# A change to a kernel

A Trainium2 kernel in raw Bass. Each change is traced through the code before it is run; then its result is given, and at the end why.

## The inputs

From the reference program:

~~~python
D_MODEL = 1024
BATCH = 1
SEQ = 512
DEPTH = 1
CHUNK = 64
QBLK = 128
ATT_HEADS = 16
ATT_HEAD_DIM = 64
ATT_WIDTH = ATT_HEADS * ATT_HEAD_DIM
POOL_WINDOWS = (2, 4, 8, 16)
POOL_GROUPS = len(POOL_WINDOWS)
POOL_WIDTH = D_MODEL
POOL_GROUP_DIM = POOL_WIDTH // POOL_GROUPS
SSM_EXPAND = 2
SSM_INNER = SSM_EXPAND * D_MODEL
SSM_HEAD_DIM = 64
SSM_HEADS = SSM_INNER // SSM_HEAD_DIM
SSM_GROUPS = 4
SSM_HEADS_PER_GROUP = SSM_HEADS // SSM_GROUPS
SSM_STATE = 128
SSM_CONV = 4
SSM_CONV_DIM = SSM_INNER + 2 * SSM_GROUPS * SSM_STATE
N_BRANCHES = 3
N_EXPERTS = 16
N_EXPERT_GROUPS = 4
EXPERTS_PER_GROUP = N_EXPERTS // N_EXPERT_GROUPS
TOP_K = 2
EXPERT_DFF = 512
MOE_BLOCK = 256
DEEPNORM_ALPHA = (2 * DEPTH) ** 0.25
DEEPNORM_BETA = (8 * DEPTH) ** -0.25
LN_EPS = 1e-5
RMS_EPS = 1e-6
IN_SPLITS = (ATT_WIDTH, ATT_WIDTH, ATT_WIDTH, ATT_HEADS, POOL_WIDTH,
             SSM_INNER, SSM_CONV_DIM, SSM_HEADS, N_BRANCHES * D_MODEL)
IN_WIDTH = sum(IN_SPLITS)
DEPTH_2 = 2
def setup_inputs(seed=0):
    out = dict(first_inputs(seed))
    for name, value in second_inputs(seed + 1).items():
        if name != "x":
            out[name + "_2"] = value
    return out
def setup_inputs(seed=0):
    import zlib
    import numpy as np
    out = dict(_drawn_inputs(seed))
    spreads = {}
    factors = {'b_forget': 44.68,
     'pool_scale': 3.384,
     'conv_b': 8.0,
     'd_skip': 6.687,
     'ssm_norm_w': 3.836,
     'b_ada': 2.943,
     'ln_ffn_b': 2.697,
     'mla_q_norm_2': 8.0,
     'mla_kv_norm_2': 8.0,
     'ssm_log_dt_2': 61.976,
     'ssm_a_re_2': 64.0,
     'ssm_a_im_2': 55.736,
     'ssm_b_re_2': 64.0,
     'ssm_b_im_2': 64.0,
     'ssm_c_re_2': 64.0,
     'ssm_c_im_2': 64.0,
     'ssm_b_glu_2': 64.0,
     'mlp_b1_2': 8.0,
     'mlp_b2_2': 6.092,
     'mod_mix_b_2': 8.0,
     'mod_ffn_b_2': 5.072,
     'ln_mix_b_2': 3.735,
     'ln_ffn_b_2': 3.889}
    for name, (base, spread) in spreads.items():
        noise = np.random.default_rng([zlib.crc32(name.encode()), seed]).standard_normal(out[name].shape)
        drawn = base * np.exp(spread * noise) if base else spread * noise
        out[name] = __import__('jax').numpy.asarray(drawn.astype(out[name].dtype))
    for name, factor in factors.items():
        out[name] = (out[name] * factor).astype(out[name].dtype)
    return out
~~~

## The kernel

This version passes the check below. Parts that the changes do not touch are left out, as marked.

~~~python
from contextlib import ExitStack, contextmanager
import math
import concourse.bass as bass
from concourse import mybir
F32 = mybir.dt.float32
I32 = mybir.dt.int32
F32R = mybir.dt.float32r
ALU = mybir.AluOpType
ACT = mybir.ActivationFunctionType
AX = mybir.AxisListType
P = 128
D = 1024
KD = D // P
T = 512
TB = T // P
# ... lines 16 to 38 left out
NE, EG, DFF = 16, 4, 512
# ... lines 40 to 43 left out
ALPHA_1 = 2 ** 0.25
# ... lines 45 to 54 left out
ALIGN = 512
# ... lines 56 to 72 left out
    at, places = 0, {}
# ... lines 74 to 76 left out
        places[name] = (at, rows)
# ... lines 78 to 80 left out
    def __init__(self, eng, sem, base=0):
        self.eng, self.sem, self.base, self.n = eng, sem, base, 0
# ... lines 83 to 94 left out
        self.nc, self.stack, self.ins = nc, stack, ins
# ... lines 96 to 104 left out
        self.ps = stack.enter_context(nc.psum_tensor("banks", [P, 8, 512], F32))
    def sb(self, name, shape, dt=F32, stack=None):
        row = 4 * math.prod(shape[1:])
        return (stack or self.stack).enter_context(self.nc.sbuf_tensor(name, shape, dt, align_bytes=ALIGN if row >= ALIGN else 32))
    @contextmanager
    def stage(self, name, *sems, primed=()):
        with ExitStack() as stack:
            s = {x: stack.enter_context(self.nc.semaphore(f"{name}_{x}")) for x in sems}
            self.primed = [(s[x], primed.count(x)) for x in dict.fromkeys(primed)]
            with self.nc.Block() as block:
                yield block, s, lambda n, shape, dt=F32: self.sb(f"{name}_{n}", shape, dt, stack)
            self.finished = list(s.values())
# ... lines 117 to 122 left out
    places, groups = vector_places()
    k.places = places
    k.ident = k.sb("ident", [P, P])
    k.ones = k.sb("ones", [P, P])
    k.future_mask = k.sb("future_mask", [P, P])
    k.past_cap = k.sb("past_cap", [P, P])
    k.cols = k.sb("cols", [P, groups * P])
# ... lines 130 to 132 left out
    k.mod = k.sb("mod", [P, 48 + 4 * 24])
# ... lines 134 to 136 left out
    k.col = lambda name, j=0: k.cols[:, places[name][0] + j:places[name][0] + j + 1]
FIRST_ROWS = ("c", "b_ada", "pool_scale", "conv_b", "ssm_norm_w", "ln_mix_g", "ln_mix_b")
def opening_stage(k, plain, xt, xn, qkv):
    ps, places, w_in, w_ada = k.ps, k.places, k.ins["w_in"][0], k.ins["w_ada"][0]
    groups = vector_places()[1]
    rows_of = {"conv_w": "k (j p) -> (k j) p", "ssm_a_re_2": "(two j) s -> j two s", "ssm_a_im_2": "(two j) s -> j two s"}
# ... lines 143 to 371 left out
                dve.tensor_scalar(xt[:, b, :], xt[:, b, :], mean[:, b:b + 1], rstd[:, b:b + 1], ALU.add, ALU.mult).then_inc(s["scaled"], 1)
# ... lines 373 to 390 left out
    for j, first in enumerate((Q0, K0, V0)):
# ... lines 392 to 401 left out
    ps = k.ps
# ... lines 403 to 406 left out
        def _(sp):
            k.clear(sp)
            ahead(sp)
        @block.tensor
        def _(pe):
            for c in range(KD):
                pe.wait_ge(s["sq_done"], c + 1)
                mm = pe.matmul(ps[:, 1, :], k.ones[:], sq[:, c, :], start=(c == 0), stop=(c == KD - 1))
            mm.then_inc(s["var_done"], 1)
# ... lines 416 to 422 left out
                dve.tensor_tensor(xc[:, c, :], xc[:, c, :], rstd[:], ALU.mult).then_inc(s["scaled"], 1)
# ... lines 424 to 440 left out
def columns(w, first, n=STRIP):
# ... lines 442 to 446 left out
        self.high_done, self.low_done, self.half_used = (stack.enter_context(k.nc.semaphore(f"half_{x}")) for x in ("high", "low", "used"))
        w_in, o = k.ins["w_in"][0], D // HALF
        gate = lambda branch: [columns(w_in, GATE0 + branch * D + n * HALF, HALF) for n in range(o)]
        rows = lambda w, first: [columns(w[first:first + D, :], n * HALF, HALF) for n in range(o)]
        self.sources, self.first = [], {}
# ... lines 452 to 462 left out
    def load(self, sp, n):
        if n >= 4:
            sp.wait_ge(self.low_done, n - 3)
        sp.dma_start(raw_half(self.k, n), self.sources[n]).then_inc(self.raw_loaded[n % 4], 16)
# ... lines 467 to 476 left out
        for kk in range(KD):
# ... lines 478 to 497 left out
    def __init__(self, k, s, sb, parts=None):
        self.k, self.s = k, s
        self.parts = sb("w_parts", [P, 2, 2, KD, HALF], F32R) if parts is None else parts
# ... lines 501 to 503 left out
    def load(self, sp, n, src, base=0):
        if n >= 4:
            sp.wait_ge(self.s["low_done"], 1 + base + n - 3)
        elif not isinstance(base, int):
            sp.wait_ge(self.s["low_done"], 1 + base)
        sp.dma_start(self.raw(n), src).then_inc(self.s[f"raw_loaded{n % 4}"], 16)
# ... lines 510 to 535 left out
    def __init__(self, k, block, s, sb, w, x=None, then=None, x_parts=None, ahead=None, parts=None):
        super().__init__(k, s, sb, parts)
        self.x = x
        self.x_parts = k.hp if x is None else x_parts if x_parts is not None else sb("x_parts", [P, 2, KD, T], F32R)
# ... lines 540 to 551 left out
        def _(pe):
            for n in range(self.HALVES):
                self.products(pe, n, self.x_parts, [k.ps[:, n * HT + f, :] for f in range(HT)], arriving=(n == 0 and x is not None))
            if then:
                then(pe)
    def scalar(self, act, epilogue=None):
        for kk in range(KD):
# ... lines 559 to 568 left out
        for kk in range(KD):
# ... lines 570 to 581 left out
    ps, n_units = k.ps, len(units)
# ... lines 583 to 615 left out
        step = Steps(dve, s["soft_step"], 2 * base)
# ... lines 617 to 659 left out
    ps, w_in = k.ps, k.ins["w_in"][0]
# ... lines 661 to 672 left out
        f_v, f_e, f_ln, ones, neg_f = (scratch[0:HEADS, j, :] for j in (0, 1, 2, 3, 7))
# ... lines 674 to 942 left out
        def _(pool):
            pool.wait_ge(s["mod_copied"], pairs)
            for j, bias in enumerate(("mod_mix_b_2", "mod_ffn_b_2")):
                at, b = 48 + 48 * j, k.places[bias][0]
                pool.tensor_tensor(k.mod[:, at:at + 48], k.mod[:, at:at + 48], k.cols[:, b:b + 48], ALU.add).then_inc(s["mod_out"], 1)
            pool.wait_ge(s["mod_out"], 2)
            for first in range(48 + KD, 48 + 96, 3 * KD):
                pool.tensor_scalar(k.mod[:, first:first + 2 * KD], k.mod[:, first:first + 2 * KD], 1.0, None, ALU.add).then_inc(s["mod_out"], 1)
# ... lines 951 to 956 left out
        tiles += ahead[:4] + [("gate", i, f) for f in range(KG)] + ahead[4:]
# ... lines 958 to 966 left out
    def __init__(self):
        self.at = 0
# ... lines 969 to 975 left out
    ps = k.ps
# ... lines 977 to 982 left out
    gates = [t for t in range(TILES) if tiles[t][0] == "gate"]
# ... lines 984 to 999 left out
        at = (RAWS + 2) * KD * P
# ... lines 1001 to 1009 left out
        room = plain[:, 0].rearrange("p v k n -> p (v k n)")
# ... lines 1011 to 1016 left out
        dt, acs, e, t1, t2, ones = (xbc[1][0:NH, n, :] for n in range(NC))
# ... lines 1018 to 1020 left out
        at = NC * T + T + CONV
# ... lines 1022 to 1049 left out
        def _(pool):
            for side in u:
                pool.memset(side[:, 0:CONV - 1], 0.0).then_inc(s["pool_zeroed"], 1)
            pool.memset(causal[:], 1.0).then_inc(s["pool_zeroed"], 1)
            pool.wait_ge(s["pool_zeroed"], 3)
            pool.affine_select(out=causal[:], in_=causal[:], compare_op=ALU.is_ge, fill=0.0, base=0, pattern=[[1, P]],
                               channel_multiplier=-1).then_inc(s["pool_zeroed"], 1)
# ... lines 1057 to 1529 left out
    def __init__(self, k, s, sb):
        self.k, self.s, self.w = k, s, k.ins["w_ada"][0]
        self.HK = KD // 2
        self.ring = sb("ada_ring", [P, 2, self.HK, STRIP])
        self.acc = sb("ada_acc", [P, ADA_STRIPS // 2, STRIP])
    def load(self, sp, n):
        s, HK = self.s, self.HK
        if n >= 2:
            sp.wait_ge(s["ada_used"], n - 1)
        src = columns(self.w[n % 2 * HK * P:(n % 2 + 1) * HK * P, :], (ADA_FIRST + n // 2) * STRIP)
        sp.dma_start(self.ring[:, n % 2], src).then_inc(s[f"ada_loaded{n % 2}"], 16)
# ... lines 1541 to 1543 left out
        step = Steps(dve, s["ada_step"], (KD - 2) * st)
        if st == ADA_STRIPS // 2:
            dve.wait_ge(s["ada_summed"], 1)
        for kk in range(KD):
# ... lines 1548 to 1571 left out
        at = ADA_FIRST * FT + n * half
# ... lines 1573 to 1575 left out
        at, n = ADA_FIRST * FT, ADA_STRIPS * FT
# ... lines 1577 to 1581 left out
def merge_stage(k, name, branch, halves, x, kt, merged):
    ps = k.ps
    PER = D // HALF
    phases = 1 + kt // KD
    N = PER * phases
# ... lines 1587 to 1589 left out
    done = 2 if last else 0
    with k.stage(name, "x_high", "x_low", "gate_ready", "vec_step", "x_back", "ada_loaded0", "ada_loaded1", "ada_step", "ada_used", "ada_summed",
                 "ada_copied", "mod_step") as (block, s, sb):
        ada = LaterStrips(k, s, sb) if last else None
        parts = k.hp if last else sb("x_parts", [P, 2, KD, T], F32R)
        gate = k.w[:, 2, :].rearrange("p (c n) -> p c n", c=KD)
# ... lines 1596 to 1634 left out
        def _(act):
# ... lines 1636 to 1642 left out
            for n in range(N):
                turn = n % PER == PER - 1 and n + 1 < N and (last or n >= PER)
# ... lines 1645 to 1686 left out
            def _(pool):
                ada.bias(pool)
def pool_stage(k, halves, pooled, merged):
    ps = k.ps
# ... lines 1691 to 1694 left out
    with k.stage("pool", "zeroed", "zeros_ready", "counted", "copied", "vec_step", "windowed", "w_loaded", "gate_ready", "tile_done",
# ... lines 1696 to 1702 left out
        gate = k.w[:, 2, :].rearrange("p (c n) -> p c n", c=KD)
# ... lines 1704 to 1772 left out
        def _(dve):
# ... lines 1774 to 1789 left out
            def combine(n):
                for c in tiles(n):
# ... lines 1792 to 1795 left out
                    dve.tensor_tensor(merged[:, c, :], merged[:, c, :], gate[:, c, :], ALU.add).then_inc(s["tile_free"], 1)
# ... lines 1797 to 1799 left out
            for n in range(N):
# ... lines 1801 to 1803 left out
                    window_means(n)
# ... lines 1805 to 1815 stand in the diff
        @block.sync
        def _(sp):
            k.clear(sp)
# ... lines 1819 to 1825 stand in the diff
                outs = [ps[:, n * HT + f, :] for f in range(HT)]
                if n < N - 1:
                    halves.products(pe, base + n, x_parts, outs, arriving=(s["x_low"], 0) if n == 0 else None)
                else:
                    halves.product(pe, base + n, 0, x_parts, outs[0], final=False).then_inc(s["seventh_done"], 1)
# ... lines 1831 to 1835 left out
        def _(act):
            def scaled(first, last):
                for c in range(first, last):
                    act.activation(k.x[:, c, :], k.x[:, c, :], ACT.Copy, scale=alpha).then_inc(s["x_scaled"], 1)
# ... lines 1840 to 1855 left out
        def _(dve):
            step = Steps(dve, s["evicted"])
            for kk in range(KD):
                dve.wait_ge(s["x_high"], kk + 1)
                dve.tensor_tensor(x_parts[:, 1, kk], x[:, kk, :], x_parts[:, 0, kk].bitcast(F32), ALU.subtract).then_inc(s["x_low"], 1)
            halves.low(dve, base + 1)
            for n in range(N):
                if n + 2 < N:
                    halves.low(dve, base + n + 2)
                for c in range(n * HT, (n + 1) * HT):
                    if c == KD - 2:
                        dve.wait_ge(s["seventh_done"], 1)
                    else:
                        dve.wait_ge(halves.half_used, base + n + 1)
                    dve.wait_ge(s["x_scaled"], c + 1)
                    step(dve.scalar_tensor_tensor(out=k.x[:, c, :], in0=ps[:, c, :], scalar=k.mod[:, gate + c:gate + c + 1], in1=k.x[:, c, :],
                                                  op0=ALU.mult, op1=ALU.add))
                    if c >= KD - 2:
                        norm.dve_shift(dve, c)
                if n < N - 1:
                    norm.dve_pair(dve, n)
# ... lines 1877 to 1884 stand in the diff
def rank_entries(step, dve, rank, above, even, val, later):
    shape = [P, val.shape[1], EG, EG]
    mine = val.rearrange("p g (n o) -> p g n o", o=1).to_broadcast(shape)
    other = val.rearrange("p g (o n) -> p g o n", o=1).to_broadcast(shape)
    step(dve.tensor_tensor(above, other, mine, ALU.is_gt))
    step(dve.tensor_tensor(even, other, mine, ALU.is_equal))
# ... lines 1891 to 1896 stand in the diff
        sem = lambda n: k.stack.enter_context(k.nc.semaphore(n))
# ... lines 1898 to 1909 stand in the diff
        order = [(0, h) for h in range(4)]
        for n in range(NS):
            order += [(n + 1, h) for h in range(4) if n + 1 < NS] + [(n, h) for h in (4, 5)]
        self.done = {at: i + 1 for i, at in enumerate(order)}
# ... lines 1914 to 1917 left out
    def low_part(self, h):
# ... lines 1919 to 1927 stand in the diff
        w = self.k.ins[("w_exp_gate", "w_exp_up", "w_exp_down")[h // 2]][0]
# ... lines 1929 to 1936 left out
    def high(self, act, n, h):
        act.wait_ge(self.raw_loaded[h], 16 * (n + 1))
        if n and h < 4:
            act.wait_ge(self.up_used, 4 * (n - 1) + h + 1)
        elif n:
            act.wait_ge(self.down_used, 2 * (n - 1) + h - 3)
        act.activation(self.high_part(h), self.raw(h), ACT.Copy).then_inc(self.high_done, 1)
    def low(self, dve, n, h):
        dve.wait_ge(self.high_done, self.done[n, h])
        dve.tensor_tensor(self.low_part(h), self.raw(h), self.high_part(h).bitcast(F32), ALU.subtract).then_inc(self.low_done, 1)
    def products(self, pe, n, h, out, x, first, start, stop):
        pe.wait_ge(self.low_done, self.done[n, h])
        for kk in range(KE):
            for j, (v, w) in enumerate(((0, 0), (0, 1), (1, 0))):
# ... lines 1951 to 1974 stand in the diff
        probs, sel, top = sb("probs", [P, TB, NE]), sb("sel", [P, TB, NE]), sb("top", [P, TB, NE])
# ... lines 1976 to 1981 left out
        ones = sb("one_each", [P, NE])
# ... lines 1983 to 1985 left out
        passed = sb("passed", [1, SPILL, NE])
        plan_f = sb("plan_f", [1, SPILL + 1])
        ht = m.plain[:, 8:10].rearrange("p h n -> p (h n)").rearrange("p (b d) -> p b d", b=TB)
# ... lines 1989 to 1996 stand in the diff
            sp.wait_ge(m.scattered, 16 * 2 * TB)
            m.load_x(sp, 0)
            for h in range(2):
                m.load(sp, 1, h)
            m.load_x(sp, 1)
            for h in range(2, 4):
# ... lines 2003 to 2016 stand in the diff
            pool.iota(number[:], pattern=[[1, NE]], base=0, channel_multiplier=0, allow_small_or_imprecise_dtypes=True).then_inc(s["consts_ready"], 1)
# ... lines 2018 to 2031 stand in the diff
            pool.sem_inc(s["all_issued"], 1)
            pool.wait_ge(m.scattered, 16 * 2 * TB)
# ... lines 2034 to 2043 stand in the diff
                if c == KD - 1:
# ... lines 2045 to 2056 stand in the diff
                    n = c // 4 * TB + b
# ... lines 2058 to 2061 left out
                    if c % 4 == 3:
                        mm.then_inc(s["y_turned"], 1)
                if c >= 2:
                    logits_of(c - 2)
            logits_of(KD - 2)
            logits_of(KD - 1)
            pe.wait_ge(s["pair_ready"], 1)
            pe.wait_ge(s["y_scaled"], 2 * TB)
            pe.wait_ge(s["squared"], 2 * TB)
            for b in range(TB):
                mm = pe.matmul(ps[0:2, 0, b * P:(b + 1) * P], pair[:, b, :], k.ident[:], start=True, stop=True)
# ... lines 2073 to 2086 stand in the diff
            def squares(n):
                act.wait_ge(s["y_turned"], n + 1)
# ... lines 2089 to 2092 left out
            def affine(c):
                act.wait_ge(s["scaled"], c + 1)
                act.activation(k.x[:, c, :], k.x[:, c, :], ACT.Identity, scale=k.col("ln_mix_g", c), bias=k.col("ln_mix_b", c)).then_inc(s["x_ready"], 1)
# ... lines 2096 to 2106 left out
            act.activation(root[:], var[:], ACT.Exp, scale=-0.5).then_inc(s["root_done"], 1)
            act.wait_ge(s["root_done"], 1)
            act.activation(turn[:, 0, :], k.ident[:], ACT.Copy, scale=root[:, 0:1]).then_inc(s["turn_ready"], 1)
            act.wait_ge(s["sel_ready"], 1)
# ... lines 2111 to 2119 stand in the diff
            for h in range(4):
                m.high(act, 0, h)
        @block.vector
        def _(dve):
# ... lines 2124 to 2126 left out
            def every(t):
                return t.rearrange("p (o n) -> p o n", o=1).to_broadcast([P, TB, NE])
            grouped = lambda t: t[:].rearrange("p b (g n) -> p (b g) n", n=EG)
            def scaled(c):
                dve.tensor_tensor(k.x[:, c, :], k.x[:, c, :], rstd, ALU.mult).then_inc(s["scaled"], 1)
# ... lines 2132 to 2144 stand in the diff
                y_scaled(n)
            dve.wait_ge(s["logits_done"], 1)
            raw = ps[:, 2, 0:TB * (NE + 1)].rearrange("p (b n) -> p b n", b=TB)
            total = raw[:, :, ONE]
# ... lines 2149 to 2163 left out
            dve.tensor_tensor(sel[:], logits, over_all(red[:]), ALU.subtract).then_inc(s["sel_ready"], 1)
            dve.scalar_tensor_tensor(out=pair[:, :, 1], in0=mean[:], scalar=-1.0, in1=root[:], op0=ALU.mult, op1=ALU.mult).then_inc(s["pair_ready"], 1)
            dve.wait_ge(s["exp_done"], 1)
# ... lines 2167 to 2174 stand in the diff
            step(dve.tensor_reduce(score[:], top[:].rearrange("p b (g n) -> p b g n", n=EG), AX.X, ALU.add))
            rank_entries(step, dve, grank[:], above[:, 0:TB], even[:, 0:TB], score[:], later[:])
            step(dve.tensor_scalar(grank[:], grank[:], 0.0, None, ALU.is_equal))
            best = grank[:].rearrange("p b g -> p (b g)").rearrange("p (g o) -> p g o", o=1).to_broadcast([P, TB * GR, EG])
# ... lines 2179 to 2207 left out
            step(dve.scalar_tensor_tensor(out=slot[:], in0=slot[:], scalar=1.0, in1=chosen[:], op0=ALU.add, op1=ALU.mult))
# ... lines 2209 to 2214 stand in the diff
                step(dve.tensor_reduce(m.weights[j][:], cmp[:], AX.X, ALU.add))
            step(dve.tensor_tensor(passed[:], end[0:1, :].rearrange("p (o n) -> p o n", o=1).to_broadcast([1, SPILL, NE]),
                                   spill_no[:].rearrange("p (n o) -> p n o", o=1).to_broadcast([1, SPILL, NE]), ALU.is_le))
# ... lines 2218 to 2224 left out
def experts_stage(k, m):
    ps = k.ps
    w1, w3, w2 = k.ins["w_exp_gate"][0], k.ins["w_exp_up"][0], k.ins["w_exp_down"][0]
    with ExitStack() as tiles, k.stage("experts", "x_turned", "x_high", "x_low", "sig_done", "gated", "hidden_done", "hidden_turned", "hidden_high", "hidden_low",
# ... lines 2229 to 2234 left out
        ht, ht_plain = shared(k, "expert_ht", [P, 2, KE, P], tiles)
# ... lines 2236 to 2268 left out
        def _(pe):
            def turn(n):
# ... lines 2271 to 2326 left out
        def _(act):
            wide = ps[:, 0:2, :].rearrange("p b n -> p (b n)")
# ... lines 2329 to 2388 left out
        def _(dve):
            wide = ps[:, 0:2, :].rearrange("p b n -> p (b n)")
# ... lines 2391 to 2437 left out
    ps = k.ps
# ... lines 2439 to 2442 left out
        def _(sp):
            k.clear(sp)
        @block.gpsimd
        def _(pool):
            for b in range(TB):
                for j in range(2):
                    pool.indirect_dma_start(rows[j][:, b, :], None, k.rows,
                                            bass.IndirectOffsetOnAxis(ap=m.slots[j][:, b:b + 1], axis=0)).then_inc(m.y_gathered[b], 16)
# ... lines 2451 to 2463 left out
        def _(pe):
            for b in range(TB):
                pe.wait_ge(s["weighed"], b + 1)
                for c in range(KD):
                    mm = pe.transpose(ps[:, c, b * P:(b + 1) * P], rows[0][:, b, c * P:(c + 1) * P], k.ident[:])
                    if b == TB - 1:
                        mm.then_inc(s["turned"], 1)
            sum_channels(k, pe, lambda c: pe.wait_ge(s["added"], c + 1))
        @block.scalar
        def _(act):
            for c in range(KD):
                act.wait_ge(s["turned"], c + 1)
                if c >= 2:
                    act.wait_ge(s["added"], c - 1)
                act.activation(t[:, c % 2, :], ps[:, c, :], ACT.Copy, scale=k.mod[:, gate + c:gate + c + 1]).then_inc(s["scaled"], 1)
# ... lines 2479 to 2481 left out
    step(dve.scalar_tensor_tensor(out=out, in0=turns, scalar=-PI_A, in1=angle, op0=ALU.mult, op1=ALU.add))
    step(dve.scalar_tensor_tensor(out=out, in0=turns, scalar=-PI_B, in1=out, op0=ALU.mult, op1=ALU.add))
    step(dve.scalar_tensor_tensor(out=out, in0=turns, scalar=-PI_C, in1=out, op0=ALU.mult, op1=ALU.add))
# ... lines 2485 to 2488 left out
    def __init__(self, k, stack):
        self.k = k
        self.done = k.stack.enter_context(k.nc.semaphore("latent_loaded"))
        self.pos = k.sb("latent_pos_i", [1, T], I32, stack)
        self.w = k.w[:, 0, 0:KD * self.WIDTH].rearrange("p (k n) -> p k n", k=KD)
# ... lines 2494 to 2496 left out
def latent_stage(k, loads, cq, ckv, k_pe, cos, sin):
    ps = k.ps
    half = ROPE // 2
    with k.stage("latent", "freq_ready", "pos_ready", "angle_done", "vec_step", "sin_done", "proj_done", "sq_done", "ms_done", "log_done",
# ... lines 2501 to 2506 left out
        root = sb("root", [P, 2, T])
        raw, swapped = sb("raw", [ROPE, T]), sb("swapped", [ROPE, T])
        NORMS = ((QL, 0, 2, "mla_q_norm_2"), (KVL, 2, 1, "mla_kv_norm_2"))
        @block.sync
        def _(sp):
            k.clear(sp)
        @block.gpsimd
        def _(pool):
            for j in range(ROPE):
                pool.memset(freq[:, j:j + 1], ROPE_THETA ** (-2.0 * (j % half) / ROPE)).then_inc(s["freq_ready"], 1)
# ... lines 2517 to 2578 left out
def rotate(step, dve, out, src, raw, swapped, cos, sin, scale, last=None):
# ... lines 2580 to 2583 left out
    step(dve.scalar_tensor_tensor(out=raw[:], in0=src, scalar=scale, in1=cos[:], op0=ALU.mult, op1=ALU.mult))
    ins = dve.tensor_tensor(out[:], raw[:], swapped[:], ALU.add)
# ... lines 2586 to 2592 left out
    def __init__(self, k, s, sb):
        self.k, self.s, self.ps = k, s, k.ps
        self.nq = QL // P
        self.wq, self.wkv = sb("wq", [P, 2, self.nq, NOPE + ROPE]), sb("wkv", [P, 2, NOPE + VD])
        self.qn, self.kn = sb("qn", [P, 2, T]), sb("kn", [P, 2, T])
        self.qp, self.v = sb("qp", [ROPE, 2, T]), sb("v", [P, 2, TB, VD])
        self.raw, self.swapped = sb("raw", [ROPE, T]), sb("swapped", [ROPE, T])
        self.p, self.pt = sb("p_tiles", [P, 3, T]), sb("pt_tiles", [P, 2, T])
        self.nmax, self.rsum, self.rinv = (sb(n, [P, self.LAST]) for n in ("nmax", "rsum", "rinv"))
# ... lines 2602 to 2604 left out
    ps = k.ps
# ... lines 2606 to 2789 left out
H_SCALE, H_SHIFT, X_SCALE, X_SHIFT, N_SCALE, N_SHIFT, O_SCALE, O_SHIFT, ROOM = range(9)
class TokenNorm:
    SEMS = ("sum_ready", "shift_done", "shifted", "d_added", "squared", "q_added", "mean_done", "var_done", "spread", "var_ready", "log_done",
            "root_done", "centred", "normed")
    FIRST = 2 * P
    def __init__(self, k, s, name, bank, sq, d_sum, q_sum):
        self.k, self.x, self.sq, self.d_sum, self.q_sum = k, k.x, sq, d_sum, q_sum
        self.shift, self.mean, self.var = (k.ps[:, bank + j, :] for j in range(3))
        self.s = {x: s[f"{name}_{x}"] for x in self.SEMS}
        self.rstd = d_sum
# ... lines 2800 to 2804 left out
        s, ones = self.s, self.k.ones[:]
        pe.wait_ge(s["d_added"], KD - 3)
        pe.matmul(self.mean, ones, self.d_sum, start=True, stop=False)
        pe.wait_ge(s["q_added"], KD - 3)
        pe.matmul(self.var, ones, self.q_sum, start=True, stop=False)
# ... lines 2810 to 2845 left out
        before = self.x[:, 0, :] if c == 1 else self.d_sum
# ... lines 2847 to 2852 left out
        before = self.sq[:, 0, :] if c == 1 else self.q_sum
# ... lines 2854 to 2867 left out
    def dve_centre(self, dve, c):
        s, x = self.s, self.x[:, c, :]
        if c == 0:
            dve.wait_ge(s["spread"], 1)
        dve.scalar_tensor_tensor(out=x, in0=self.mean, scalar=-1.0 / D, in1=x, op0=ALU.mult, op1=ALU.add).then_inc(s["centred"], 1)
# ... lines 2873 to 2883 left out
def tail_stage(k, layer, w_mix, x_parts, big, divided, out=None, ahead=None, beside=None):
    ps, w1, w2 = k.ps, k.ins["mlp_w1_2"][layer], k.ins["mlp_w2_2"][layer]
# ... lines 2886 to 2894 left out
    norm_sems = [f"{a}_{x}" for a in ("mix", "ffn") for x in TokenNorm.SEMS]
    with k.stage(name, "high_done", "low_done", "tile_done", "cols_step", "x_scaled", "evicted", "h_done", "x_high", "x_low", "x_ready",
                 "relu_done", "squared", "hidden_high", "hidden_low", "added", "next_high", "next_low", "out_ready", "turned", "out_copied", "stored",
                 *norm_sems, *(() if beside is None else S5Parameters.SEMS)) as (block, s, sb):
# ... lines 2899 to 3267 left out
    def load(self, sp, s):
        k, J = self.k, S5_TILES
        for g2, side in enumerate(S5_SIDES):
            sp.dma_start(self.dt[side, :], k.ins["ssm_log_dt_2"].rearrange("l (two j) -> two l j", two=2)[g2].to_broadcast([STATE, J]),
                         allow_slow_non_contiguous=True).then_inc(s["dt_loaded"], 16)
        for r, name in enumerate(("ssm_b_re_2", "ssm_b_im_2")):
            for g2, side in enumerate(S5_SIDES):
                sp.dma_start(self.b_raw[side, r], k.ins[name][0].rearrange("(two j) s c -> two s j c", two=2)[g2]).then_inc(s["b_loaded"], 16)
# ... lines 3276 to 3397 left out
class S5Responses:
    SEMS = ("c_loaded", "d_loaded", "zeroed", "vec_step", "c_turned", "c_copied", "x_out", "v_loaded")
    PART = S5_PART
    def __init__(self, k, par, room, sb):
        J = S5_TILES
        self.k, self.par = k, par
        self.c_both = room.rearrange("p (r j g c) -> p r j g c", r=2, j=J, g=2)
        self.d_row = sb("s5_d_row", [P, 2, J, GC])
        free = k.w[:, 0, :]
        self.c_raw = free[:, 0:2 * KD * STATE].rearrange("p (r k s) -> p r k s", r=2, k=KD)
# ... lines 3408 to 3477 left out
def s5_stage(k, tab, par, resp, u, g, g_parts, parts, raw):
    ps = k.ps
    J, C, JQ = S5_TILES, S5_CHUNK, S5_PART
# ... lines 3481 to 3486 left out
    with k.stage("s5", "v_loaded", "turn_loaded", "zeroed", "k_done", "k_copied", "k_final", "k_stored", "k_loaded", "b_turned", "b_copied",
# ... lines 3488 to 3519 left out
        def _(pool):
            pool.memset(tab.k_t[:], 0.0).then_inc(s["zeroed"], 1)
            pool.wait_ge(s["b_turned"], 8)
            for n in range(2):
                pool.memset(x[n][:, :, :, 0:1], 0.0).then_inc(s["x_zeroed"], 1)
            pool.wait_ge(s["k_stored"], 16)
            pool.memset(x[2][:, :, :, 0:1], 0.0).then_inc(s["x_zeroed"], 1)
# ... lines 3527 to 3695 left out
        def _(dve):
            step = Steps(dve, s["vec_step"])
            def scan(b):
# ... lines 3699 to 3711 left out
                two = step.start(dve.tensor_tensor(w[:, 1], w[:, 1], m[:, 1], ALU.subtract))
# ... lines 3713 to 3732 left out
                two = step.start(dve.tensor_tensor(m[:, 1, :, past], c[:, :, past], z[:, 1, :, past], ALU.mult))
# ... lines 3734 to 3738 left out
            def gelu(b):
# ... lines 3740 to 3743 left out
                for n in range(2 * b, 2 * b + 2):
# ... lines 3745 to 3748 left out
                    y, by = (v.rearrange("p (j e c) -> p j e c", j=4, c=GC) for v in (ps[:, y_bank(b, n % 2), :], q[:, n % 3]))
# ... lines 3750 to 3771 left out
def glu_stage(k, g, g_parts, z_parts, ahead, parts):
    ps, w = k.ps, k.ins["ssm_w_glu_2"][0]
    N = D // HALF
    REST = (KD // 2 - 1, KD - 1)
    ORDER = [kk for kk in range(KD) if kk not in REST] + list(REST)
    with k.stage("glu", "sig_done", "gated", "z_high", "z_low", "next_high", "next_low", *SplitProducts.SEMS, primed=SplitProducts.PRIMED) as (block, s, sb):
        lin = SplitProducts(k, s, sb, parts)
        loaded = 16 * (k.raw_base[0] + 1)
# ... lines 3780 to 3847 left out
class S5Input:
    HK = KD // 2
    LOADS = 4
    def __init__(self, k, big):
        self.k, self.parts = k, big
# ... lines 3853 to 3856 left out
    def load(self, sp, n):
        w = self.k.ins["ssm_w_in_2"][0]
        rows, cols = slice(n % 2 * self.HK * P, (n % 2 + 1) * self.HK * P), slice(n // 2 * STRIP, (n // 2 + 1) * STRIP)
        sp.dma_start(self.raw(n), w[rows, cols].rearrange("(k p) n -> p k n", p=P)).then_inc(self.k.raw_loaded[n], 16)
# ... lines 3861 to 3865 left out
def s5_in_stage(k, u, source, tab, resp):
    ps = k.ps
    HK, LOADS = source.HK, source.LOADS
    with k.stage("s5_in", "high_done", "low_done", "u_done", "copied", *S5Responses.SEMS) as (block, s, sb):
        x_parts = k.hp2
        resp.place(s, sb)
        @block.sync
        def _(sp):
            k.clear(sp)
            resp.load(sp)
        @block.gpsimd
        def _(pool):
            resp.zero(pool)
# ... lines 3879 to 3904 left out
        def _(dve):
            for n in range(2, LOADS):
                dve.wait_ge(s["high_done"], n - 1)
                source.low(dve, n, s["low_done"])
            dve.wait_ge(s["low_done"], 2)
            resp.vector(dve, tab)
# ... lines 3911 to 3917 left out
def second_block(k, out):
    col = lambda name, layer: (lambda c: k.col(name, layer * KD + c))
# ... lines 3920 to 3948 left out
def build(nc, ins, out):
    with ExitStack() as stack:
        k = Kernel(nc, stack, ins)
        constant_tiles(k)
        with ExitStack() as strips:
            k.w = k.sb("w", [P, 3, KD * STRIP], stack=strips)
            flat = k.w[:].rearrange("p s n -> p (s n)")
            k.qkv_raw = flat[:, 0:2 * 3 * KD * P].rearrange("p (r j k n) -> p r j k n", r=2, j=3, k=KD)
# ... lines 3957 to 3962 stand in the diff
                k.dt_bias, k.a_log = (k.sb(name, [G_SSM * R_SSM, 1], stack=mix) for name in ("dt_bias", "a_log"))
                k.d_col = k.sb("d_col", [P, KI], stack=mix)
                merged = k.sb("merged", [P, KD, T], stack=mix)
                with ExitStack() as branch:
# ... lines 3967 to 3974 left out
                    pool_stage(k, halves, o, merged)
                with ExitStack() as branch:
                    ys_parts, ys = shared(k, "ys", [P, 2, KD, T], branch)
                    ys = ys.rearrange("p v k t -> p (v k) t")
# ... lines 3979 to 3988 stand in the diff
        second_block(k, out)
_INS = ["x", "c", "w_in", "b_forget", "w_attn_o", "w_pool", "pool_scale", "conv_w", "conv_b", "dt_bias", "a_log", "d_skip",
        "ssm_norm_w", "w_ssm_o", "w_out", "w_ada", "b_ada", "ln_mix_g", "ln_mix_b", "ln_ffn_g", "ln_ffn_b", "w_router",
        "b_router", "w_exp_gate", "w_exp_up", "w_exp_down", "c_2", "positions_2", "mla_w_in_2", "mla_q_norm_2", "mla_w_qb_2",
# ... lines 3993 to 4011 left out
~~~

## The check

Each version is built for the chip and then run in the instruction-level simulator with its race detector on. The run must end, and the outputs must be finite and agree with the reference within bounds. A version can fail by a data race, a semaphore race, a deadlock, NaN or inf, wrong values, a read of memory that it has not written, or a refusal by the build. The simulator fills memory that was never written with NaN and refuses most reads of bytes that still belong to an earlier tile.

## Change 1, to the kernel above

~~~diff
--- before.py
+++ after.py
@@ -1805,11 +1805,11 @@
                 elif n > PER:
                     combine(n - 1)
             combine(N - 1)
-def residual_stage(k, name, halves, x, x_parts, alpha, gate, mod_rows, first):
+def residual_stage(k, name, halves, x, x_parts, alpha, gate, mod_rows, first, router):
     ps = k.ps
     base, N = halves.first[name], D // HALF
     norm_sems = [f"norm_{x}" for x in TokenNorm.SEMS]
-    with k.stage(name, "x_high", "x_low", "x_scaled", "seventh_done", "evicted", "rows_stored", *norm_sems) as (block, s, sb):
+    with k.stage(name, "x_high", "x_low", "x_scaled", "seventh_done", "evicted", "rows_stored", "router_loaded", "wide_ready", *norm_sems) as (block, s, sb):
         sq, sums = sb("sq", [P, 2, T]), sb("sums", [P, 2, T])
         norm = TokenNorm(k, s, "norm", 0, sq, sums[:, 0, :], sums[:, 1, :])
         rstd = ps[:, 3, :]
@@ -1819,7 +1819,11 @@
             for j in range(2):
                 sp.dma_start(mod_rows[j:j + 1, :].rearrange("o (c p) -> p (o c)", p=P), k.mod[:, first + j * KD:first + (j + 1) * KD],
                              allow_slow_non_contiguous=True).then_inc(s["rows_stored"], 16)
+            router.load(sp, s["router_loaded"])
             sp.wait_ge(s["rows_stored"], 32)
+        @block.gpsimd
+        def _(pool):
+            router.widen(pool, first, s["router_loaded"], s["wide_ready"])
         @block.tensor
         def _(pe):
             for n in range(N):
@@ -1877,8 +1881,8 @@
             norm.dve_centre(dve, 0)
             norm.dve_centre(dve, 1)
             norm.dve_var(dve)
-            for c in range(2, KD):
-                norm.dve_centre(dve, c)
+            norm.dve_centre(dve, 2)
+            norm.dve_centre(dve, 3)
 EH = 6
 NS = NE + 1
 HALVES = 2 * KE
@@ -1891,6 +1895,27 @@
     step(dve.tensor_tensor(even, even, later.rearrange("p (o n) m -> p o n m", o=1).to_broadcast(shape), ALU.mult))
     step(dve.tensor_tensor(above, above, even, ALU.add))
     step(dve.tensor_reduce(rank, above, AX.X, ALU.add))
+ONE, SHIFT, BIAS, WIDE = NE, NE + 1, 2 * NE + 1, 2 * NE + 2
+class Router:
+    ROOM = 2048
+    def __init__(self, k):
+        self.k = k
+        at = (k.nc.sbuf_top - self.ROOM) // ALIGN * ALIGN
+        self.wide = k.nc.alloc_sbuf_tensor_at("router_wide", [P, KD, WIDE], F32, offset=at)
+        self.br = k.nc.alloc_sbuf_tensor_at("router_b", [P, NE], F32, offset=at + 4 * KD * WIDE)
+    def load(self, sp, loaded):
+        sp.dma_start(self.wide[:, :, SHIFT:SHIFT + NE], self.k.ins["w_router"].rearrange("(k p) n -> p k n", p=P)).then_inc(loaded, 16)
+        sp.dma_start(self.br[:], self.k.ins["b_router"].rearrange("(o n) -> o n", o=1).to_broadcast([P, NE])).then_inc(loaded, 16)
+    def widen(self, pool, shift, loaded, done):
+        k, at = self.k, self.k.places["ln_mix_b"][0]
+        pool.memset(self.wide[:, :, ONE:ONE + 1], 1.0).then_inc(done, 1)
+        pool.tensor_copy(self.wide[:, :, BIAS:BIAS + 1], k.cols[:, at:at + KD].rearrange("p (k o) -> p k o", o=1)).then_inc(done, 1)
+        pool.wait_ge(loaded, 32)
+        for first, col in ((0, shift + KD), (SHIFT, shift)):
+            by = k.mod[:, col:col + KD].rearrange("p (k o) -> p k o", o=1).to_broadcast([P, KD, NE])
+            if first == SHIFT:
+                pool.wait_ge(done, 3)
+            pool.tensor_tensor(self.wide[:, :, first:first + NE], self.wide[:, :, SHIFT:SHIFT + NE], by, ALU.mult).then_inc(done, 1)
 class Experts:
     def __init__(self, k, stack):
         self.k = k
@@ -1898,12 +1923,11 @@
         self.weights = [k.sb(f"weights{j}", [P, TB], F32, stack) for j in range(2)]
         self.slots = [k.sb(f"slots{j}", [P, TB], I32, stack) for j in range(2)]
         self.plan = k.sb("plan", [1, SPILL + 1], I32, stack)
-        self.wr, self.br = k.sb("router_w", [P, KD, NE], stack=stack), k.sb("router_b", [P, NE], stack=stack)
         self.xg = k.sb("expert_x", [P, 2, D], stack=stack)
         self.parts, self.plain = shared(k, "expert_parts", [P, 2 * EH, KE * STRIP], stack)
         self.rows = k.rows.rearrange("(p n) d -> p n d", p=P)
-        self.router_loaded, self.scattered, self.high_done, self.low_done, self.up_used, self.down_used = (
-            sem(n) for n in ("router_loaded", "rows_scattered", "expert_high", "expert_low", "expert_up_used", "expert_down_used"))
+        self.scattered, self.high_done, self.low_done, self.up_used, self.down_used = (
+            sem(n) for n in ("rows_scattered", "expert_high", "expert_low", "expert_up_used", "expert_down_used"))
         self.x_loaded = [sem(f"expert_x_loaded{n}") for n in range(2)]
         self.raw_loaded = [sem(f"expert_loaded{h}") for h in range(EH)]
         self.y_gathered = [sem(f"y_gathered{b}") for b in range(TB)]
@@ -1919,9 +1943,6 @@
         return self.parts[:, 2 * h + 1]
     def tile(self, h, low, kk):
         return self.parts[:, 2 * h + low, kk * STRIP:(kk + 1) * STRIP]
-    def load_router(self, sp):
-        sp.dma_start(self.wr[:], self.k.ins["w_router"].rearrange("(k p) n -> p k n", p=P)).then_inc(self.router_loaded, 16)
-        sp.dma_start(self.br[:], self.k.ins["b_router"].rearrange("(o n) -> o n", o=1).to_broadcast([P, NE])).then_inc(self.router_loaded, 16)
     def load(self, sp, n, h, e=None):
         if n:
             sp.wait_ge(self.low_done, self.done[n - 1, h])
@@ -1951,24 +1972,25 @@
                 mm = pe.matmul(out, x[:, v, first + kk, :], self.tile(h, w, kk), start=(start and kk == 0 and j == 0),
                                stop=(stop and kk == KE - 1 and j == 2))
         mm.then_inc(self.up_used if h < 4 else self.down_used, 1)
-def routing_stage(k, m, mod_rows, shift):
+def routing_stage(k, m, mod_rows, router):
     ps = k.ps
     GR = NE // EG
     BIG = float(2 * NBLK * P)
     rstd = ps[:, 3, :]
     y_bank = lambda n: (4, 5, 6, 7, 0, 1, 4, 5)[n]
-    ONE, SHIFT, BIAS, WIDE = NE, NE + 1, 2 * NE + 1, 2 * NE + 2
-    with k.stage("routing", "consts_ready", "wide_ready", "rows_loaded", "wide_loaded", "scaled", "x_ready", "y_turned",
+    ON_PE = 2
+    with k.stage("routing", "consts_ready", "centred", "rows_ready", "rows_loaded", "wide_loaded", "scaled", "x_ready", "y_turned",
                  "y_scaled", "squared", "logits_done", "bias_ready", "var_ready", "log_done", "root_done", "turn_ready", "pair_ready", "pair_turned",
                  "pair_copied", "sel_ready", "exp_done", "vec_step", "chosen_ready", "pos_done", "h_turned", "h_copied",
                  "slots_ready", "all_issued") as (block, s, sb):
         lg = sb("logits", [P, TB, NE])
-        wide, const = sb("wide", [P, KD, WIDE]), sb("const", [P, WIDE])
-        scale_b, row_pair = sb("scale_b", [P, D]), sb("row_pair", [2, D])
+        wide, const = router.wide, sb("const", [P, WIDE])
+        both_b, row_pair, room = sb("both_b", [P, 2, D]), sb("row_pair", [2, D]), sb("room", [P, 2, D])
+        shift_b, scale_b = both_b[:, 0, :], both_b[:, 1, :]
         neg_bias, centre, mean, square, var, root = (sb(n, [P, w]) for n, w in
                                                      (("neg_bias", 1), ("centre", TB), ("mean", TB), ("square", TB), ("var", TB), ("root", TB)))
         part = sb("part", [P, 2 * TB])
-        pair, pair_rows, turn = sb("pair", [P, TB, 2]), sb("pair_rows", [2, T]), sb("turn", [P, TB, P])
+        pair, pair_rows, turn = sb("pair", [P, TB, 2]), sb("pair_rows", [2, T]), sb("turn", [P, ON_PE, P])
         ys = m.plain[:, 10:12].rearrange("p h n -> p (h n)").rearrange("p (b d) -> p b d", b=TB)
         junk = m.plain[:, 6, 0:2 * T].rearrange("p (n t) -> p n t", n=2)
         chosen, share = sb("chosen", [P, TB, NE]), sb("share", [P, TB, NE])
@@ -1989,8 +2011,8 @@
         @block.sync
         def _(sp):
             k.clear(sp)
-            m.load_router(sp)
-            sp.dma_start(scale_b[:], mod_rows[1:2, :].to_broadcast([P, D])).then_inc(s["wide_loaded"], 16)
+            for j in (1, 0):
+                sp.dma_start(both_b[:, j, :], mod_rows[j:j + 1, :].to_broadcast([P, D])).then_inc(s["wide_loaded"], 16)
             sp.dma_start(row_pair[:], mod_rows).then_inc(s["rows_loaded"], 16)
             for h in range(EH):
                 m.load(sp, 0, h)
@@ -2003,14 +2025,7 @@
                 m.load(sp, 1, h)
         @block.gpsimd
         def _(pool):
-            pool.memset(wide[:, :, ONE:ONE + 1], 1.0).then_inc(s["wide_ready"], 1)
-            pool.tensor_copy(wide[:, :, BIAS:BIAS + 1], k.cols[:, k.places["ln_mix_b"][0]:k.places["ln_mix_b"][0] + KD].rearrange("p (k o) -> p k o", o=1)
-                             ).then_inc(s["wide_ready"], 1)
-            pool.memset(pair[:, :, 0:1], 1.0).then_inc(s["wide_ready"], 1)
-            pool.wait_ge(m.router_loaded, 32)
-            for at, col in ((0, shift + KD), (SHIFT, shift)):
-                by = k.mod[:, col:col + KD].rearrange("p (k o) -> p k o", o=1).to_broadcast([P, KD, NE])
-                pool.tensor_tensor(wide[:, :, at:at + NE], m.wr[:], by, ALU.mult).then_inc(s["wide_ready"], 1)
+            pool.memset(pair[:, :, 0:1], 1.0).then_inc(s["consts_ready"], 1)
             pool.memset(earlier[:], 1.0).then_inc(s["consts_ready"], 1)
             pool.memset(later[:], 1.0).then_inc(s["consts_ready"], 1)
             pool.memset(ones[:], 1.0).then_inc(s["consts_ready"], 1)
@@ -2018,14 +2033,17 @@
             pool.iota(back[:], pattern=[[-1, NE]], base=NE - 1, channel_multiplier=0, allow_small_or_imprecise_dtypes=True).then_inc(s["consts_ready"], 1)
             pool.iota(spill_no[:], pattern=[[1, SPILL]], base=0, channel_multiplier=0,
                       allow_small_or_imprecise_dtypes=True).then_inc(s["consts_ready"], 1)
-            pool.wait_ge(s["consts_ready"], 6)
+            pool.wait_ge(s["consts_ready"], 7)
             pool.affine_select(out=earlier[:], in_=earlier[:], compare_op=ALU.is_ge, fill=0.0, base=-1,
                                pattern=[[1, P]], channel_multiplier=-1).then_inc(s["consts_ready"], 1)
             pool.affine_select(out=later[:], in_=later[:], compare_op=ALU.is_ge, fill=0.0, base=-1,
                                pattern=[[1, EG], [-1, EG]], channel_multiplier=0).then_inc(s["consts_ready"], 1)
             pool.wait_ge(s["slots_ready"], 1)
             for b in range(TB):
-                pool.wait_ge(s["h_copied"], 2 * b + 2)
+                if b < ON_PE:
+                    pool.wait_ge(s["h_copied"], 2 * b + 2)
+                else:
+                    pool.wait_ge(s["rows_ready"], b - ON_PE + 1)
                 for j in range(2):
                     pool.indirect_dma_start(k.rows, bass.IndirectOffsetOnAxis(ap=m.slots[j][:, b:b + 1], axis=0),
                                             ht[:, b, :], None).then_inc(m.scattered, 16)
@@ -2034,10 +2052,6 @@
         @block.tensor
         def _(pe):
             def logits_of(c):
-                if c == 0:
-                    pe.wait_ge(s["wide_ready"], 5)
-                    for kk in range(KD):
-                        pe.matmul(ps[:, 2, P:P + WIDE], k.ones[:], wide[:, kk, :], start=(kk == 0), stop=(kk == KD - 1))
                 for b in range(TB):
                     mm = pe.matmul(ps[:, 2, b * (NE + 1):(b + 1) * (NE + 1)], k.x[:, c, b * P:(b + 1) * P], wide[:, c, 0:NE + 1],
                                    start=(c == 0 and b == 0), stop=(c == KD - 1 and b == TB - 1))
@@ -2045,12 +2059,12 @@
                     mm.then_inc(s["logits_done"], 1)
             def rows_of(n):
                 b, h = n // 2, n % 2
-                if n >= 4:
-                    pe.wait_ge(s["h_copied"], n - 3)
                 pe.wait_ge(s["turn_ready"], b + 1)
                 out = ps[:, 4 + n % 4, :]
                 pe.matmul(out, turn[:, b, :], ys[:, b, h * STRIP:(h + 1) * STRIP], start=True, stop=False)
                 pe.matmul(out, pair_rows[:, b * P:(b + 1) * P], row_pair[:, h * STRIP:(h + 1) * STRIP], start=False, stop=True).then_inc(s["h_turned"], 1)
+            for kk in range(KD):
+                pe.matmul(ps[:, 2, P:P + WIDE], k.ones[:], wide[:, kk, :], start=(kk == 0), stop=(kk == KD - 1))
             for c in range(KD):
                 pe.wait_ge(s["x_ready"], c + 1)
                 for b in range(TB):
@@ -2073,14 +2087,13 @@
             mm.then_inc(s["pair_turned"], 1)
             pe.wait_ge(s["pair_copied"], 1)
             pe.wait_ge(s["rows_loaded"], 16)
-            for n in range(4):
-                rows_of(n)
-            pe.wait_ge(s["consts_ready"], 8)
+            pe.wait_ge(s["consts_ready"], 9)
+            rows_of(0)
             pe.wait_ge(s["chosen_ready"], 1)
             flat = chosen[:].rearrange("p b n -> p (b n)")
             pe.matmul(ps[:, 3, 0:TB * NE], earlier[:], flat, start=True, stop=True)
             pe.matmul(ps[:, 3, TB * NE:2 * TB * NE], k.ones[:], flat, start=True, stop=True).then_inc(s["pos_done"], 1)
-            for n in range(4, 2 * TB):
+            for n in range(1, 2 * ON_PE):
                 rows_of(n)
         @block.scalar
         def _(act):
@@ -2111,9 +2124,9 @@
             act.activation(probs[:], sel[:], ACT.Exp).then_inc(s["exp_done"], 1)
             act.wait_ge(s["pair_turned"], 1)
             act.activation(pair_rows[:], ps[0:2, 0, :], ACT.Copy).then_inc(s["pair_copied"], 1)
-            for b in range(1, TB):
+            for b in range(1, ON_PE):
                 act.activation(turn[:, b, :], k.ident[:], ACT.Copy, scale=root[:, b:b + 1]).then_inc(s["turn_ready"], 1)
-            for n in range(2 * TB):
+            for n in range(2 * ON_PE):
                 act.wait_ge(s["h_turned"], n + 1)
                 row = ht[:, n // 2, :].rearrange("p (k c q) -> p c q k", k=KD, c=KD)[:, n % 2 * 4:(n % 2 + 1) * 4]
                 act.activation(row, ps[:, 4 + n % 4, :].rearrange("p (c q k) -> p c q k", c=4, k=KD), ACT.Copy).then_inc(s["h_copied"], 1)
@@ -2132,13 +2145,24 @@
             def y_scaled(n):
                 h, b = n // TB, n % TB
                 if n == 0:
-                    dve.wait_ge(s["wide_loaded"], 16)
+                    dve.wait_ge(s["wide_loaded"], 32)
                 dve.wait_ge(s["squared"], n + 1)
                 dve.tensor_tensor(ys[:, b, h * STRIP:(h + 1) * STRIP], ps[:, y_bank(n), :], scale_b[:, h * STRIP:(h + 1) * STRIP],
                                   ALU.mult).then_inc(s["y_scaled"], 1)
-            for c in range(KD):
+            def centred(c):
+                dve.scalar_tensor_tensor(out=k.x[:, c, :], in0=ps[:, 1, :], scalar=-1.0 / D, in1=k.x[:, c, :], op0=ALU.mult,
+                                         op1=ALU.add).then_inc(s["centred"], 1)
+            scaled(0)
+            centred(4)
+            centred(5)
+            scaled(1)
+            centred(6)
+            centred(7)
+            for c in range(2, KD):
+                if c >= 4:
+                    dve.wait_ge(s["centred"], c - 3)
                 scaled(c)
-                if c == 1:
+                if c == 2:
                     step(dve.tensor_reduce(neg_bias[:], k.cols[:, k.places["ln_mix_b"][0]:k.places["ln_mix_b"][0] + KD], AX.X, ALU.add))
                     dve.tensor_scalar(neg_bias[:], neg_bias[:], -1.0 / KD, None, ALU.mult).then_inc(s["bias_ready"], 1)
             for n in range(2 * TB):
@@ -2167,8 +2191,8 @@
             step(dve.tensor_reduce(red[:], probs[:], AX.X, ALU.add))
             step(dve.reciprocal(red[:], red[:]))
             step(dve.tensor_tensor(probs[:], probs[:], over_all(red[:]), ALU.mult))
-            step(dve.tensor_tensor(sel[:], probs[:], every(m.br[:]), ALU.add))
-            dve.wait_ge(s["consts_ready"], 8)
+            step(dve.tensor_tensor(sel[:], probs[:], every(router.br[:]), ALU.add))
+            dve.wait_ge(s["consts_ready"], 9)
             rank_entries(step, dve, grouped(chosen), above[:], even[:], grouped(sel), later[:])
             step(dve.tensor_scalar(chosen[:], chosen[:], float(TOP), None, ALU.is_lt))
             step(dve.tensor_tensor(top[:], sel[:], chosen[:], ALU.mult))
@@ -2209,6 +2233,12 @@
             step(dve.tensor_reduce(g[1][:], slot[:], AX.X, ALU.max))
             step(dve.tensor_copy(m.slots[0][:], g[0][:]))
             dve.tensor_scalar(m.slots[1][:], g[1][:], -1.0, None, ALU.add).then_inc(s["slots_ready"], 1)
+            for b in range(ON_PE, TB):
+                u, row = room[:, b % 2, :], ht[:, b, :].rearrange("p (k c q) -> p c q k", k=KD, c=KD)
+                step(dve.scalar_tensor_tensor(out=u, in0=scale_b, scalar=pair[:, b, 1:2], in1=shift_b, op0=ALU.mult, op1=ALU.add))
+                natural = lambda v: v.rearrange("p (c q k) -> p c q k", c=KD, k=KD)
+                dve.scalar_tensor_tensor(out=row, in0=natural(ys[:, b, :]), scalar=root[:, b:b + 1], in1=natural(u), op0=ALU.mult,
+                                         op1=ALU.add).then_inc(s["rows_ready"], 1)
             for j, of in enumerate((low, slot)):
                 step(dve.tensor_tensor(cmp[:], of[:], over_all(g[j][:]), ALU.is_equal))
                 step(dve.tensor_tensor(cmp[:], cmp[:], share[:], ALU.mult))
@@ -3957,6 +3987,7 @@
             after, size = 2 * 3 * KD * P, KD // 2 * STRIP
             k.mod_w = [flat[:, after + n * size:after + (n + 1) * size].rearrange("p (k n) -> p k n", k=KD // 2) for n in range(3)]
             halves = Halves(k, stack)
+            router = Router(k)
             mod_rows = nc.dram_tensor("mod_rows", (2, D), F32, kind="Internal").ap()
             with ExitStack() as mix:
                 k.hp, plain = shared(k, "h_parts", [P, 2, KD, T], mix)
@@ -3979,10 +4010,10 @@
                     halves_plain = halves.place_shared("ssm_parts", branch)
                     ssm_stage(k, ys, halves, halves_plain)
                     merge_stage(k, "merge_ssm", 2, halves, ys, KI, merged)
-                    residual_stage(k, "mix_out", halves, merged, ys_parts, ALPHA_1, 16, mod_rows, 24)
+                    residual_stage(k, "mix_out", halves, merged, ys_parts, ALPHA_1, 16, mod_rows, 24, router)
             with ExitStack() as ffn:
                 experts = Experts(k, ffn)
-                routing_stage(k, experts, mod_rows, 24)
+                routing_stage(k, experts, mod_rows, router)
                 experts_stage(k, experts)
                 combine_stage(k, experts, 40)
         k.w = k.sb("w_second", [P, 2, KD * STRIP])
~~~

### Trace

1. Hunks in order.
 - residual_stage signature: adds `router` and semaphores `router_loaded`, `wide_ready`.
 - sp: `router.load`. A gpsimd block runs `router.widen`.
 - DVE: centring stops after c=3.
 - `Router`: tiles `router_wide` [P,8,34] and `router_b` [P,16] at a fixed address near `sbuf_top`.
 - `Experts`: loses wr, br, router_loaded and load_router.
 - routing_stage: `ON_PE = 2`; semaphores `centred` and `rows_ready` in, `wide_ready` out; tiles both_b, room; turn shrinks to 2.
 - sp: two broadcasts on `wide_loaded`.
 - pool: widening removed, the pair memset moves to `consts_ready`; waits 6 to 7; scatter waits split.
 - PE: wide_ready wait removed, const matmul hoisted, wait 8 to 9, rows_of 0..3 only.
 - ACT: two blocks of rows. DVE: centring 4..7, rows 2 and 3.
 - build: Router constructed and passed.

2. Router memory. wide is 8*34*4 = 1088 bytes, br 64, so 1152 of a 2048 room, and rounding `at` down to 512 only widens it. br starts at `at + 1088`, the end of wide. In routing, both_b adds 4096 net of scale_b and room adds 8192; wide, turn and the old wr/br give back 1088, 1024 and 576. Net growth is about 9600 bytes. The total cannot be formed: the `shared` tiles and other residents are left out. Whether a stack tile reaches the fixed range is not decided by printed lines.

3. widen. Increments of `done`: memset gives 1, copy 2. Pool then waits `loaded` 32, two DMAs of 16, so both are complete. The first product reads columns SHIFT.. and writes 0..15, giving 3. The second waits `done` >= 3 and rewrites SHIFT in place, giving 4. Does the in-place write overtake the first read? The wait for 3 needs all three earlier instructions, so no. k.mod is only read here, and SBUF operands are legal for this engine.

4. Who waits for the fourth increment? Nothing in the block; PE in routing reads `wide` at once. The stage boundary stands between, which also has to carry the centred x written by DVE and rstd in bank 3 into routing. The router DMAs themselves were waited for by pool, and rows_stored by sp, so no transfer is outstanding there.

5. Centring. `TokenNorm(k, s, "norm", 0, ...)` puts mean in bank 1; routing's `centred` reads ps[:, 1, :] with -1/D, the same arithmetic as dve_centre. DVE order: scaled 0, centred 4, 5, scaled 1, centred 6, 7, scaled 2, 3, then 4 with wait 1, 5 with 2, 6 with 3, 7 with 4. Each chunk is covered by its own count.
 Does PE overwrite bank 1 first? Block n=5 (c=4, b=1) writes bank 1 and waits x_ready 5, thus scaled 5, an instruction queued after centred(7) on DVE, a strict FIFO. Bank 2 gets the hoisted const group, whose start clears bits only; the later logits group with start at c=0 uses columns 0..67, and columns 128..161 keep their data. Closed.

6. Mod rows. `wide_loaded` takes two DMAs, wait 32: full. mod_rows row 0 is shift, row 1 scale, and both_b[:, j] follows. rows: ys*root + (scale*pair1 + shift) with pair1 = -mean*root, matching the PE form. room uses b%2 for b=2,3, so no slot is reused; `step` orders u before its read. Pool waits rows_ready 1 and 2 for b=2,3, and h_copied 2 and 4 for b=0,1. ACT makes 4 h_copied increments, PE 4 h_turned. Banks 4..7 are used once each, so the dropped h_copied wait in rows_of is not needed. No count is unreachable.

7. consts_ready. Pool increments: pair, earlier, later, ones, number, back, spill_no: 7, then two selects: 9. Waits of 7 and 9 agree. DVE and PE both wait 9 before `later` and `earlier` are used.

8. The pair tile. Its column 0 is written by `pool.memset(pair[:, :, 0:1], 1.0).then_inc(s["consts_ready"], 1)`. Its first reader is PE: `pe.matmul(ps[0:2, 0, b * P:(b + 1) * P], pair[:, b, :], k.ident[:], ...)`, which reads both columns. Which wait covers column 0? Before, `logits_of(0)` carried `pe.wait_ge(s["wide_ready"], 5)`, and those five were ones column, copy, pair memset and two products; the pair memset was among them. That line is gone.

9. Waits in front of the read now: x_ready, the four unprinted lines 2058 to 2061 in the turning loop, `pair_ready` 1, `y_scaled` 8, `squared` 8. `pe.wait_ge(s["consts_ready"], 9)` comes later, after pair_turned and pair_copied.
 Is there an indirect path from pool? pair_ready comes from DVE's write of pair[:, :, 1], and DVE's printed consts_ready wait of 9 is after that, behind exp_done and sel. y_scaled waits wide_loaded, sp DMAs, and squared. squared and x_ready come from ACT after y_turned and scaled. None of these printed lines consumes a pool increment. Pool is waited for by none of them, and pool itself waits only on its own count until slots_ready.

10. Could left-out lines close it? Lines 2149 to 2163 on DVE and 2096 to 2106 on ACT are not printed. They handle logits, statistics and the root, and nothing of the iota tiles or masks is visible as needed there. The Trainium skill's overview states that engines run in parallel and synchronize only through semaphores, so the memset being pool's first instruction gives timing, not order. In practice the memset will land first, so values would come out right, but the accesses are unordered.

11. Weighing. Riskiest arithmetic and counts agree; space is unformed. The one finding is the pair column: a pool write and a PE read of the same bytes, whose only ordering wait went out with the wide_ready block. On every schedule the pair has no printed order, so a race detector is expected to report it. The forecast is a data race on `pair`, with a space refusal or an unseen wait as the remaining doubt.

Verdict before the run: it fails with a data race (chance of passing: 14 in 100).

### Result

The version failed with a data race.

~~~text
RaceCondition: Single-core race (core 0)
READ(routing_pair) without proper synchronization with prior op WRITE(routing_pair) which is Pool instruction #43, but this READ is only synchronized with Pool instructions through #42.
Prior Instruction I-9820 :  PL Memset out=[dt.float32@routing_pair_set:[[8, 128], [2, 4]]] mode=Const constant=1065353216  update:S[routing_consts_ready]++1
Current Instruction I-9950 :  PE Matmult wait:S[routing_squared]>=8 out=[dt.float32@banks_set:[[4096, 2], [1, 128]]] in=[dt.float32@ident_set:[[128, 128], [1, 128]], dt.float32@routing_pair_set:[[8, 128], [1, 2]]] start_tensor_calc=True stop_tensor_calc=True tile_size=(128, 32) tile_position=(0, 0) 
~~~

## Trying a fix

Steps 8 and 9 found it: Pool instruction #43, I-9820, is the unwaited `routing_pair` memset, and I-9950 the PE read, reached with `routing_squared` >= 8. The existing `consts_ready` wait for 9 must precede that read; moved there, it still covers `earlier`.

~~~diff
--- before.py
+++ after.py
@@ -2080,4 +2080,5 @@
             logits_of(KD - 2)
             logits_of(KD - 1)
+            pe.wait_ge(s["consts_ready"], 9)
             pe.wait_ge(s["pair_ready"], 1)
             pe.wait_ge(s["y_scaled"], 2 * TB)
@@ -2088,5 +2089,4 @@
             pe.wait_ge(s["pair_copied"], 1)
             pe.wait_ge(s["rows_loaded"], 16)
-            pe.wait_ge(s["consts_ready"], 9)
             rows_of(0)
             pe.wait_ge(s["chosen_ready"], 1)
~~~

Nine is the whole count of `consts_ready`, so the moved wait covers the pair memset and leaves no later increment to race. Pool reaches nine by waiting only on its own seven, so no cycle arises; tiles and totals stay as they were. The remaining doubt is a second fault behind the first, likely in the rows that DVE now builds from `pair`, `root` and `ys`, whose ordering leans on the unprinted body of `Steps`. Chance of passing: 86 in 100.

The patched version passed the check.

The pass confirms that the message's race is gone and that no second fault shows, `Steps` doubt included; the patched version was not run on a chip. The patch cures the fault: PE now has the order before it reads `pair`. It gives up an overlap, since those matmuls now also wait for the other tiles counted in the nine, both selects included. Only the increment of the pair memset had to be ordered ahead of that read, so the "must" of the try is too strict: a wait for all nine is one way to give the order.

## Why change 1 failed

The rule comes from the message: a PE read must be synchronized with the Pool write it follows. In the passing kernel, `pe.wait_ge(s["wide_ready"], 5)` in `logits_of` gave that order, ahead of every read of `pair`.

The Trainium skill's big-picture page calls unsynchronized concurrent access to the same memory a real hazard. Being early in Pool's program gives no order against PE; whether a chip would return a wrong result was not run.

The trace in hindsight. The forecast was right, and steps 8 and 9 decided it. The counts recompute: 1152 bytes for the router tiles, about 9600 bytes of growth, 7 then 9 increments, columns 0..67 and 128..161. Step 10 rested on left-out DVE and ACT lines, and its "In practice the memset will land first" is a guess, not run on a chip. The message settles that no unseen wait ordered the two. The patched version passes with the same allocations, which settles the space doubt of step 2 for the build.

To carry over. When a change deletes or moves a semaphore wait, list every increment that wait counted and check that each access it ordered is still ordered ahead of the accesses that depend on it, by a wait on that engine, through a chain over another engine or by a stage boundary; here one of five increments belonged to a tile other than the one being moved.
